# A change to a kernel

A Trainium2 kernel in raw Bass. Each change is traced through the code before it is run; then its result is given, and at the end why.

## The inputs

From the reference program:

~~~python
D_MODEL = 1024
BATCH = 1
SEQ = 128
DEPTH = 2
DEC_BATCH = 1
DEC_SEQ = 512
PAST_LEN = 128
GRID_W = 64
EPS = 1e-6
CONV_W = 512
CONV_K = 3
GLA_HEADS = 4
GLA_DK = 128
GLA_DV = 128
GLA_QK_W = GLA_HEADS * GLA_DK
GLA_W = GLA_HEADS * GLA_DV
GLA_RANK = 16
GLA_TAU = 16.0
GLA_CHUNK = 64
ATT_HEADS = 8
ATT_KV_HEADS = 2
ATT_GROUP = ATT_HEADS // ATT_KV_HEADS
HEAD_DIM = 64
ATT_W = ATT_HEADS * HEAD_DIM
KV_W = ATT_KV_HEADS * HEAD_DIM
WINDOW = 128
BLOCK = 128
ROPE_THETA = 10000.0
N_BRANCH = 3
BRANCH_W = 512
N_EXPERT_GROUPS = 4
EXPERTS_PER_GROUP = 4
N_EXPERTS = N_EXPERT_GROUPS * EXPERTS_PER_GROUP
TOP_K = 2
D_EXPERT = 256
SPLITS = (CONV_W, CONV_W, CONV_W, GLA_QK_W, GLA_QK_W, GLA_W, GLA_W, GLA_RANK, GLA_RANK, ATT_W, KV_W, KV_W, D_MODEL, D_MODEL, D_MODEL)
N_IN = sum(SPLITS)
NEG_INF = -1e30
kernel_name = "hybrid_diffusion_prefix_step"
_drawn_inputs = setup_inputs
def setup_inputs(seed: int = 0) -> dict:
    key = jax.random.key(seed)
    ks = jax.random.split(key, 27)
    D = D_MODEL
    def nrm(i, shape, scale):
        return jax.random.normal(ks[i], shape, jnp.float32) * scale
    return {
        "x_prompt": nrm(0, (BATCH, SEQ, D), 1.0),
        "x_sample": nrm(1, (DEC_BATCH, DEC_SEQ, D), 1.0),
        "state_gla": nrm(2, (DEC_BATCH, DEPTH, 2, GLA_HEADS, GLA_DK, GLA_DV), 0.5),
        "cache_k": nrm(3, (DEC_BATCH, DEPTH, PAST_LEN, ATT_KV_HEADS, HEAD_DIM), 1.0),
        "cache_v": nrm(4, (DEC_BATCH, DEPTH, PAST_LEN, ATT_KV_HEADS, HEAD_DIM), 1.0),
        "c": nrm(5, (DEC_BATCH, D), 1.0),
        "c_ctx": nrm(6, (D,), 1.0),
        "w_ada": nrm(7, (DEPTH, D, 6 * D), 0.5 * D ** -0.5),
        "b_ada": nrm(8, (DEPTH, 6 * D), 0.02),
        "norm1_g": 1.0 + nrm(9, (DEPTH, D), 0.02),
        "norm2_g": 1.0 + nrm(10, (DEPTH, D), 0.02),
        "w_in": nrm(11, (DEPTH, D, N_IN), D ** -0.5),
        "conv_w": nrm(12, (DEPTH, CONV_K, CONV_W), CONV_K ** -0.5),
        "gla_w_gate": nrm(13, (DEPTH, 2, GLA_RANK, GLA_QK_W), GLA_RANK ** -0.5),
        "gla_b_gate": 1.0 + nrm(14, (DEPTH, 2, GLA_QK_W), 0.5),
        "gla_norm_g": 1.0 + nrm(15, (DEPTH, GLA_W), 0.02),
        "attn_sink": nrm(16, (DEPTH, ATT_HEADS), 0.5),
        "w_branch": nrm(17, (DEPTH, N_BRANCH, BRANCH_W, D), BRANCH_W ** -0.5),
        "w_out": nrm(18, (DEPTH, D, D), D ** -0.5),
        "w_route_group": nrm(19, (DEPTH, D, N_EXPERT_GROUPS), D ** -0.5),
        "b_route_group": nrm(20, (DEPTH, N_EXPERT_GROUPS), 0.01),
        "w_route_expert": nrm(21, (DEPTH, D, N_EXPERTS), D ** -0.5),
        "b_route_expert": nrm(22, (DEPTH, N_EXPERTS), 0.01),
        "w_exp_gate": nrm(23, (DEPTH, N_EXPERTS, D, D_EXPERT), D ** -0.5),
        "w_exp_up": nrm(24, (DEPTH, N_EXPERTS, D, D_EXPERT), D ** -0.5),
        "w_exp_down": nrm(25, (DEPTH, N_EXPERTS, D_EXPERT, D), D_EXPERT ** -0.5),
        "final_norm_g": 1.0 + nrm(26, (D,), 0.02),
    }
def setup_inputs(seed=0):
    import zlib
    import numpy as np
    out = dict(_drawn_inputs(seed))
    spreads = {}
    factors = {'state_gla': 8.0,
     'cache_k': 3.459,
     'cache_v': 3.142,
     'norm2_g': 3.519,
     'gla_norm_g': 5.393,
     'attn_sink': 8.0,
     'b_route_group': 8.0,
     'b_route_expert': 8.0,
     'final_norm_g': 2.796}
    for name, (base, spread) in spreads.items():
        noise = np.random.default_rng([zlib.crc32(name.encode()), seed]).standard_normal(out[name].shape)
        drawn = base * np.exp(spread * noise) if base else spread * noise
        out[name] = jnp.asarray(drawn.astype(out[name].dtype))
    for name, factor in factors.items():
        out[name] = (out[name] * factor).astype(out[name].dtype)
    return out
~~~

## The kernel

This version passes the check below. Parts that the changes do not touch are left out, as marked.

~~~python
from contextlib import ExitStack
import numpy as np
import concourse.bass as bass
import concourse.mybir as mybir
F32 = mybir.dt.float32
F32R = mybir.dt.float32r
I32 = mybir.dt.int32
BF16 = mybir.dt.bfloat16
U32 = mybir.dt.uint32
ALU = mybir.AluOpType
ACT = mybir.ActivationFunctionType
AX = mybir.AxisListType
P = 128
DEPTH, D = 2, 1024
KC = D // P
SAMPLE, PROMPT = 512, 128
TOK = SAMPLE + PROMPT
TILES = TOK // P
PT = TILES - 1
# ... lines 20 to 22 left out
HEADS, DK, DV, CHUNK = 4, 128, 128, 64
# ... lines 24 to 26 left out
RANK, TAU = 16, 16.0
AH, KVH, HD = 8, 2, 64
# ... lines 29 to 34 left out
SET = 1
# ... lines 36 to 38 left out
ADA_BLOCKS = 6
ADA_PAIRS = ADA_BLOCKS // 2
ADA_TOP = 3 * 32 + 2
# ... lines 42 to 48 stand in the diff
         (1, 0): ("yA", 2), (1, 1): ("Q", 2), (1, 2): ("mA", 3), (1, 4): ("yA", 3),
         (2, 0): ("mA", 4), (2, 1): ("Q", 3), (2, 2): ("yA", 4), (2, 4): ("mA", 5),
# ... lines 51 to 57 left out
UNITS = len(ORDER)
U_OUT = UNIT["out", 0]
LRW = 3 * RANK
# ... lines 61 to 82 left out
    return 2 if ORDER[item[2]][0] in ("lr", "Q", "yC") else 1
N_BR = 3
RAW, SPL = 6, 3
# ... lines 86 to 93 left out
EXU = 12
ONEHOTS = 8
EARLY = 2
ROUND_UNITS = NE // 2 * EXU
CONST = {}
_at = 0
for _name, _n in (("ident", P), ("rot", P), ("iota", P), ("strip", 4 * P), ("fwd", CHUNK),
                  ("bwd", CHUNK), ("prio", NG), ("base", NE), ("tokid", 2 * TILES), ("cst", 2), ("thr", 4)):
# ... lines 102 to 108 stand in the diff
def shape_constants():
    t = np.zeros((P, CONST_COLS), np.float32)
    def put(name, v):
        a, n = CONST[name]
        t[:, a:a + n] = v
    r = np.arange(P)
    put("ident", np.eye(P))
    rot = np.zeros((P, P))
    half = HD // 4
    for m in range(P):
        rot[(m + half) if m % (2 * half) < half else (m - half), m] = -1.0 if m % (2 * half) < half else 1.0
# ... lines 120 to 125 stand in the diff
    strip[:, 3 * P:] = np.where(r[None, :] <= r[:, None], 0.0, -BIG)
    put("strip", strip)
    s, c = (r % CHUNK)[:, None], np.arange(CHUNK)[None, :]
    put("fwd", s <= c)
    put("bwd", s >= c)
# ... lines 131 to 145 left out
def build(nc, a, out_yp, out_ys, out_st, out_ck, out_cv):
    with ExitStack() as ctx:
        ctx.enter_context(nc.allow_non_contiguous_dma(reason="small vectors, one element per partition"))
        sems = []
        def sem(name):
            sems.append(ctx.enter_context(nc.semaphore(name)))
            return sems[-1]
# ... lines 153 to 156 left out
        def at(name, shape, dt, offset):
            return nc.alloc_sbuf_tensor_at(name, shape, dt, offset=offset)
# ... lines 159 to 164 left out
        ROW = 4 * TOK
        o_ht = room(2 * KC * ROW)
        o_yhi = room(12 * ROW)
        o_ylo = room(12 * ROW)
        o_w = room(2 * KC * ROW + 64)
        o_m = room(5 * ROW)
        raw = own("raw", [P, RAW, 1024])
        w_hi = own("w_hi", [P, SPL, 1024], F32R)
        w_lo = own("w_lo", [P, SPL, 1024], F32R)
        con = own("con", [P, CONST_RES])
        condT = own("condT", [P, KC, 2])
# ... lines 176 to 186 left out
        def C(name):
            c, n = CONST[name]
# ... lines 189 to 194 stand in the diff
        hT_lo = at("hT_lo", [P, KC, TOK], F32R, o_ht + KC * ROW)
        yT_hi = at("yT_hi", [P, 12, TOK], F32R, o_yhi)
        yT_lo = at("yT_lo", [P, 12, TOK], F32R, o_ylo)
        zT_hi = at("zT_hi", [P, KC, TOK], F32R, o_w)
        zT_lo = at("zT_lo", [P, KC, TOK], F32R, o_w + KC * ROW)
        x = at("x", [P, TILES, D], F32, o_yhi)
        gt = at("gt", [P, 2, D], F32, o_yhi + 8 * ROW)
        raw_more = at("raw_more", [P, EXU - RAW, 1024], F32, o_ylo)
        modA = at("modA", [P, 2, D], F32, o_ylo)
        modB = at("modB", [P, 2, D], F32, o_ylo + 8192)
        hbuf = at("hbuf", [P, 2, D], F32, o_ylo + 16384)
# ... lines 206 to 211 stand in the diff
        En = at("En", [P, 2, TOK], F32, o_w + 6 * ROW)
        osq = at("osq", [P, TILES, DV], F32, o_w + 6 * ROW)
        tv = at("tv", [P, TILES, P], F32, o_w + 8 * ROW)
        zb = at("zb", [P, 2, TOK], F32, o_w + 9 * ROW)
        sp_ = at("sp_", [P, 2, TOK], F32, o_w + 11 * ROW)
        E_ = at("E_", [P, 2, TOK], F32, o_w + 13 * ROW)
        upad = at("upad", [P, TOK + 4], F32, o_w + 15 * ROW)
# ... lines 219 to 308 left out
        ps = ctx.enter_context(nc.psum_tensor("ps", [P, 8, 512], F32))
        psf = ps[:, :, :].rearrange("p b c -> p (b c)")
        def pair(i, n=TOK, m=P):
            return psf[0:m, 1024 * i:1024 * i + n]
# ... lines 313 to 321 left out
        mod_d = nc.dram_tensor("mod_scratch", (2, ADA_BLOCKS, D), F32, kind="Internal").ap()
        x_d = nc.dram_tensor("x_scratch", (TOK, D), F32, kind="Internal").ap()
        h2_d = nc.dram_tensor("h2_scratch", (TOK, D), F32, kind="Internal").ap()
# ... lines 325 to 338 stand in the diff
        s_v, s_r, s_tv, s_lr = sem("v_ready"), sem("r_silu_ready"), sem("tv_ready"), sem("lr_ready")
        s_tvT, s_tvt = sem("tvT_copied"), sem("tv_turned")
        s_gqk, s_gz, s_gzb, s_gsp, s_gcb, s_gE, s_gin = (sem(n) for n in (
            "gla_q_k_copied", "gla_gate_logits", "gla_gate_biased", "gla_softplus", "gla_decay_sums", "gla_exps", "gla_qk_decayed"))
        s_gkT, s_gke, s_gatt, s_gam, s_gds, s_gst, s_go, s_gsq, s_gss, s_grs, s_gy, s_gyT = (sem(n) for n in (
            "gla_kend_transposed", "gla_kend_copied", "gla_scores", "gla_scores_masked", "gla_state_steps", "gla_states",
            "gla_out", "gla_squares", "gla_square_sums", "gla_rstd", "gla_y", "gla_y_transposed"))
        s_gyt = sem("gla_y_taken")
        s_st0 = [sem(f"state_loaded{i}") for i in range(2)]
        s_ya, s_yb, s_yc = sem("conv_y_ready"), sem("gla_y_ready"), sem("attn_y_ready")
        s_kraw, s_rot, s_rope, s_kt, s_kc, s_qc = (sem(n) for n in (
            "attn_raw_copied", "attn_rotated", "attn_roped", "attn_keys_turned", "attn_keys_copied", "attn_prompt_copied"))
        s_sc, s_sce, s_nm, s_ex, s_p, s_pt, s_pte, s_ao = (sem(n) for n in (
# ... lines 352 to 361 left out
        r_hi, r_lo, r_used = sem("expert_unit_hi"), sem("expert_unit_lo"), sem("expert_unit_used")
# ... lines 363 to 366 left out
        s_yg = [gather_sem(f"token_rows_loaded{i}") for i in range(TILES)]
        r_first, s_done = sem("first_row_weighed"), sem("layer_done")
        r_added = [sem(f"round_added{i}") for i in range(TILES)]
        s_fsd, s_fy = sem("final_root"), sem("final_ready")
        s_fg, s_out, s_sto = sem("final_gain_loaded"), sem("outputs_stored"), sem("states_stored")
# ... lines 372 to 381 left out
        def u_cols(u):
# ... lines 383 to 395 stand in the diff
            return SET + LANDED["unit", l, u]
# ... lines 397 to 422 left out
        def hold(eng):
            eng.sem_inc(s_held[eng.engine])
# ... lines 425 to 435 left out
        def score_bank(i, b):
            return ((0, 1), (1, 4))[b == PT][i]
        def ktiles(b):
            lo_, hi_ = span(b)
            return (hi_ - lo_) // P
# ... lines 441 to 449 stand in the diff
                    sp.wait_ge(s_split, SET + item[1] * UNITS + item[2] + 1)
                elif item[0] == "ada":
                    sp.wait_ge(s_ada, SET + (item[1] * ADA_PAIRS + item[2] // 2) * KC + item[3] + 1)
                else:
                    sp.wait_ge(s_mrow, SET + item[1] * ADA_PAIRS + item[2] + 1)
            def load_ada(item):
                _, l, b, k = item
                j = SLOT[item]
                sp.dma_start(raw[:, j, :], w_ada_u[ds(l * D + k * P, P), b * D:(b + 1) * D]).then_inc(s_raw[j], 16)
# ... lines 459 to 481 left out
            def load_unit(l, u):
                what, i = ORDER[u]
                slot, landed = raw[:, unit_slot(l, u), :], s_raw[unit_slot(l, u)]
                if what in ("v", "out"):
                    j = i % 4
                    dst = slot.rearrange("p (k n) -> p k n", k=2)
                    from_, col = (w_in_u, C_GV) if what == "v" else (w_out_u, 512 * (i // 4))
                    sp.dma_start(dst, from_[:, ds(l * KC + 2 * j, 2), col:col + 512]).then_inc(landed, 16)
                elif what == "lr":
                    dst = slot[:, 0:KC * LRW].rearrange("p (k n) -> p k n", k=KC)
                    sp.dma_start(dst[:, :, 0:2 * RANK], w_in_u[:, ds(l * KC, KC), C_LF:C_LF + 2 * RANK]).then_inc(landed, 16)
                    sp.dma_start(dst[:, :, 2 * RANK:], w_in_u[:, ds(l * KC, KC), C_LB:C_LB + RANK]).then_inc(landed, 16)
                elif what == "Q":
                    dst = slot.rearrange("p (k g n) -> p k g n", k=KC, g=KVH)
# ... lines 496 to 498 left out
                elif what == "yC":
                    for g in range(KVH):
                        dst = raw[HD * g:HD * (g + 1), unit_slot(l, u), 0:4 * P].rearrange("p (k n) -> p k n", k=4)
                        sp.dma_start(dst, w_br_c[:, (l * N_BR + 2) * KVH + g, :, i * P:(i + 1) * P]).then_inc(landed, 16)
                elif what in ("yA", "yB"):
                    dst = slot[:, 0:4 * P].rearrange("p (k n) -> p k n", k=4)
                    b = 0 if what == "yA" else 1
                    sp.dma_start(dst, w_br_u[:, ds(l * 12 + 4 * b, 4), i * P:(i + 1) * P]).then_inc(landed, 16)
                else:
                    col = {"tv": C_TV, "q": C_GQ, "k": C_GK, "r": C_GR, "K": C_TK, "c": C_AC, "h": C_AH, "b": C_AB,
                           "mA": C_MA, "mB": C_MB, "mC": C_MC}[what] + i * P
                    dst = slot.rearrange("p (k n) -> p k n", k=KC)
                    sp.dma_start(dst, w_in_u[:, ds(l * KC, KC), col:col + P]).then_inc(landed, 16)
# ... lines 512 to 533 stand in the diff
                now = rounds_now(sp, l)
                sp.wait_ge(s_split, SET + (l + 1) * UNITS)
                if l + 1 < DEPTH:
                    sp.wait_ge(s_mrow, SET + (l + 1) * ADA_PAIRS + 1)
# ... lines 538 to 541 left out
                with sp.Fori(0, now) as r:
                    g = (done + r) * ROUND_UNITS
                    def load(turn, j, e, q):
                        sp.wait_ge(r_lo, SET + g + turn * EXU + j + 1)
                        dst = raw_slot(j % EXU)
                        if q < 4:
                            c = (l * NE + e) * KC + 2 * q
                            dst = dst.rearrange("p (k i f) -> p k i f", k=2, i=2)
# ... lines 550 to 568 left out
            for t in range(TILES):
                sp.wait_ge(s_fy, SET + t + 1)
                dst = out_ys[0, t * P:(t + 1) * P, :] if t < PT else out_yp[0]
                sp.dma_start(dst, x[:, t, :]).then_inc(s_out, 16)
# ... lines 573 to 575 left out
        def _(pool):
            set_semaphores(pool, 1)
            nc.gpsimd.memset(info[:, :], 0).then_inc(s_init, 1)
            def split(l, u):
                slot, hi, lo = unit_slot(l, u), hi_of(ring_of(u)), lo_of(ring_of(u))
                n = u_cols(u)
# ... lines 582 to 588 stand in the diff
                nc.gpsimd.tensor_tensor(lo[:, 0:n], raw[:, slot, 0:n], hi[:, 0:n].bitcast(F32),
                                        ALU.subtract).then_inc(s_split, 1)
            for l in range(DEPTH):
                if l:
                    before = rounds_before(pool, l)
                    pool.wait_ge(r_used, SET + SPL + before * ROUND_UNITS)
# ... lines 595 to 598 left out
                done = rounds_before(pool, l)
# ... lines 600 to 603 left out
                with pool.Fori(0, now) as r:
# ... lines 605 to 621 left out
                    for t in range(TILES):
                        for k in range(2):
                            hold(pool)
                            nc.gpsimd.indirect_dma_start(
                                out=yg[:, t, k, :], out_offset=None, in_=ye_d,
                                in_offset=bass.IndirectOffsetOnAxis(ap=pos[:, k, t:t + 1].bitcast(U32), axis=0)).then_inc(s_yg[t], 16)
        @block.scalar
# ... lines 629 to 642 stand in the diff
                act.drain()
                A(sd[:, t:t + 1], ss[:, t:t + 1], ACT.Sqrt, bias=eps, scale=1.0 / D).then_inc(done_, 1)
# ... lines 645 to 647 left out
            def store_mod(l, p):
                act.wait_ge(s_mrow, SET + l * ADA_PAIRS + p + 1)
                rows_ = mod_d.rearrange("g b (c n) -> g (b c) n", c=2)
                for g in range(2):
                    act.dma_start(rows_[g, 4 * p:4 * p + 4, :], mrow[g:P:32, :]).then_inc(s_mst, 16)
# ... lines 653 to 668 stand in the diff
                        wait_added(t, before)
                        root(t, s_sd)
# ... lines 671 to 673 left out
                act.dma_start(ckd[:, :], a["cache_k"].rearrange("b l p k d -> p (b l) (k d)")[:, l, :]).then_inc(s_lay2, 16)
# ... lines 675 to 683 stand in the diff
                def used(what, i):
                    return SET + l * UNITS + UNIT[what, i] + 1
# ... lines 686 to 692 left out
                def gla_softplus(h):
                    hh = l * HEADS + h
                    for d in range(2):
                        act.wait_ge(s_gzb, SET + hh * 2 + d + 1)
# ... lines 697 to 703 left out
                def gla_exps(h):
                    hh = l * HEADS + h
                    for d in range(2):
                        act.wait_ge(s_gcb, SET + hh * 2 + d + 1)
                        A(E_[:, d, :], cb[:, d, :], ACT.Exp, scale=1.0 / TAU)
                        A(En[:, d, :], cb[:, d, :], ACT.Exp, scale=-1.0 / TAU).then_inc(s_gE, 1)
# ... lines 710 to 714 left out
                def gla_k(h):
# ... lines 716 to 718 left out
                    nc.scalar.copy(in_two(ks[:, :]), two(2)).then_inc(s_gqk, 1)
                def gla_r(h):
                    act.wait_ge(s_used, used("r", h))
                    if h:
                        act.wait_ge(s_yb, SET + l * HEADS + h)
                    A(in_two(rgT[:, :]), two(3), ACT.Silu).then_inc(s_r, 1)
                act.wait_ge(s_used, used("lr", 0))
                nc.scalar.copy(in_two(lrT[:, :]), two(3, LRW)).then_inc(s_lr, 1)
                act.wait_ge(s_used, used("tv", 0))
                nc.scalar.copy(in_two(tvT[:, :]), two(2)).then_inc(s_tvT, 1)
                gla_state_loads(0)
# ... lines 730 to 741 stand in the diff
                for h in range(HEADS):
                    hh = l * HEADS + h
                    for d in range(2):
                        act.wait_ge(s_gkT, SET + hh * 2 + d + 1)
                        nc.scalar.copy(zb[:, d, :], pair(2 + d)).then_inc(s_gke, 1)
                    act.wait_ge(s_used, used("c", h))
                    if h:
                        act.wait_ge(s_cu, SET + l * 4 + h)
                    nc.scalar.copy(in_two(csb[:, :]), two(2)).then_inc(s_cc, 1)
# ... lines 751 to 837 left out
                for n in range(KC):
# ... lines 839 to 842 left out
                    for i, what in enumerate(("mB", "mC")):
# ... lines 844 to 850 left out
                        A(in_two(sg[:, i, :]), two(merge_pair(n, 2 * i)), ACT.Sigmoid).then_inc(s_sig, 1)
                        if n == KC // 2 and i == 0:
                            store_mod(l, 1)
                act.wait_ge(s_used, SET + l * UNITS + U_OUT)
                if l == 0:
                    act.dma_start(x[:, 0:PT, :], xs).then_inc(s_xload, 16)
                    act.dma_start(x[:, PT, :], a["x_prompt"][0]).then_inc(s_xload, 16)
                else:
                    act.dma_start(x[:, :, :], x_d.rearrange("(t p) d -> p t d", p=P)).then_inc(s_xload, 16)
# ... lines 860 to 866 stand in the diff
                    if t >= 2:
                        act.wait_ge(s_rl, SET + l * TILES + t - 1)
                    nc.scalar.copy(h2T[:, t % 2, :, :], pair(t % 2, 1024).rearrange("p (k n) -> p k n", k=KC)).then_inc(s_h2T, 1)
# ... lines 870 to 876 left out
                load_mod(gt, 5, s_gtl)
                copy_h2(PT)
                act.wait_ge(s_gx, SET + l + 1)
                A(gex[:, :, :], gex[:, :, :], ACT.Exp)
# ... lines 881 to 887 stand in the diff
                hold(act)
                with act.Fori(0, now) as r:
                    act.wait_ge(r_added[TILES - 1], SET + done + r)
                    g = done + r
                    def half(turn, j):
                        act.wait_ge(s_rawx[j % EXU], SET + (g * (NE // 2) + turn + j // EXU + 1) * 32)
                        act.wait_ge(r_used, SET + g * ROUND_UNITS + turn * EXU + j + 1)
                        nc.scalar.copy(w_hi[:, j % SPL, :], raw_slot(j % EXU)).then_inc(r_hi, 1)
                    def turned_rows(turn, e):
                        act.wait_ge(r_T, SET + g * NE + turn * 2 + e + 1)
                        nc.scalar.copy(xT_hi[:, e % 2, :, :], pair(0, 1024).rearrange("p (k n) -> p k n", k=KC)).then_inc(r_Thi, 1)
# ... lines 899 to 939 left out
        def _(dve):
            dve.sem_inc(r_lo, EXU)
# ... lines 942 to 944 left out
            def norm_tile(l, which, t):
# ... lines 946 to 948 left out
                        dve.wait_ge(s_h2s[t % 2], SET + 16 * (l * tiles_of(t) + t // 2))
# ... lines 950 to 959 stand in the diff
                    V.tensor_tensor(hT_lo[:, :, t * P:(t + 1) * P], pair(2 + t % 2, 1024).rearrange("p (k n) -> p k n", k=KC),
                                    hT_hi[:, :, t * P:(t + 1) * P].bitcast(F32), ALU.subtract).then_inc(s_hT, 1)
                def add_rows(l, p):
                    pairs = l * ADA_PAIRS + p
# ... lines 964 to 970 stand in the diff
                        dve.drain()
                        ins = V.scalar_tensor_tensor(mrow[r, :], mrow[r, :], 1.0, raw[r, j, 512:], ALU.add, ALU.mult)
                    ins.then_inc(s_mrow, 1)
                def first_norm(t):
# ... lines 975 to 985 stand in the diff
                    hT_low(t)
# ... lines 987 to 992 left out
                    V.memset(attm[d][:, :, :], 0.0)
# ... lines 994 to 1000 stand in the diff
                dve.drain()
                def gate_bias(h):
                    for d in range(2):
                        dve.wait_ge(s_gz, SET + (l * HEADS + h) * 2 + d + 1)
                        V.tensor_scalar(in_two(zb[:, d, :]), two(d), b_gate[:, d, h:h + 1], None, ALU.add).then_inc(s_gzb, 1)
# ... lines 1006 to 1088 left out
                def gla_y(h):
# ... lines 1090 to 1092 left out
                    V.scalar_tensor_tensor(rgT[:, :], pair(0), g_norm[:, h:h + 1], rgT[:, :], ALU.mult, ALU.mult).then_inc(s_gyt, 1)
                    dve.drain()
                    V.tensor_copy(yT_hi[:, 4 + h, :], rgT[:, :])
                    dve.drain()
                    V.tensor_tensor(yT_lo[:, 4 + h, :], rgT[:, :], yT_hi[:, 4 + h, :].bitcast(F32), ALU.subtract).then_inc(s_yb, 1)
                gate_bias(0)
                decay_sums(0)
                decayed(0)
                for h in range(HEADS):
                    masked_scores(h)
                    states(h)
                    conv_u(h)
# ... lines 1105 to 1202 left out
                for hf in range(2):
                    for t in range(TILES):
# ... lines 1205 to 1209 left out
                        if t < PT:
                            dve.wait_ge(s_out_tile, SET + (l * 2 + hf) * PT + t + 1)
                        else:
                            dve.wait_ge(s_used, SET + l * UNITS + U_OUT + 4 * (hf + 1))
# ... lines 1214 to 1216 left out
                        if hf:
                            dve.wait_ge(s_sd, SET + (l * 2 + 1) * TILES + t + 1)
# ... lines 1219 to 1225 stand in the diff
                                b_rt[:, :].rearrange("p (o n) -> p o n", o=1).broadcast_to([P, TILES, NG + NE]), ALU.add)
# ... lines 1227 to 1294 left out
                done = rounds_before(dve, l)
                now = rounds_now(dve, l)
                hold(dve)
                with dve.Fori(0, now) as r:
# ... lines 1299 to 1337 left out
                    def turned_hidden(turn, e):
                        src = ps[:, 6, 256 * (e % 2):256 * (e % 2) + 256].rearrange("p (k n) -> p k n", k=2)
# ... lines 1340 to 1385 left out
        def _(pe):
            pe.sem_inc(r_used, SPL)
            set_semaphores(pe, 4)
            mm = nc.tensor.matmul
            tr = nc.tensor.transpose
            def passes(ring):
                return ((hi_of(ring), 0), (hi_of(ring), 1), (lo_of(ring), 0))
            def feature(l, what, n, b, act_pair, nk=KC, m=P, chunk0=0):
                u = UNIT[what, n]
                ring = ring_of(u)
# ... lines 1396 to 1402 left out
            def tokens(l, what, n, act_pair, bank, tile_done=None):
                u, j = UNIT[what, n], n % 4
                ring = ring_of(u)
                pe.wait_ge(s_split, SET + l * UNITS + u + 1)
                for kk in range(2):
                    k = 2 * j + kk
                    cols = slice(512 * kk, 512 * kk + 512)
                    for t in range(TILES):
                        for i, (w, h) in enumerate(passes(ring)):
                            ins = mm(ps[:, bank(t), :], act_pair[h][:, k, t * P:(t + 1) * P], w[:, cols],
                                     start=(k == 0 and i == 0), stop=(k == KC - 1 and i == 2))
                        if tile_done is not None and k == KC - 1 and t < PT:
                            ins.then_inc(tile_done, 1)
                ins.then_inc(s_used, 1)
            def ada_quad(l, p, k):
# ... lines 1418 to 1422 left out
                for c in range(4):
                    rows_ = raw[:, SLOT["ada", l, 2 * p + c // 2, k], 512 * (c % 2):512 * (c % 2) + 512]
# ... lines 1425 to 1432 stand in the diff
                    pe.wait_ge(s_info, SET + l)
# ... lines 1434 to 1442 stand in the diff
                        pe.wait_ge(s_hT, SET + l * TILES + t - 1)
# ... lines 1444 to 1450 stand in the diff
                        for c in range(2):
                            ins = mm(ps[:, 2 * d + c, 0:HT], w_gate[r, h * DK:(h + 1) * DK], lrT[r, HT * c:HT * (c + 1)], start=True, stop=True)
                        ins.then_inc(s_gz, 1)
                def gla_scores(h):
                    hh = l * HEADS + h
                    for d in range(2):
                        pe.wait_ge(s_gin, SET + hh * 2 + d + 1)
# ... lines 1458 to 1464 stand in the diff
                        if h and d == 0:
                            pe.wait_ge(s_gyt, SET + hh)
                        elif h:
# ... lines 1468 to 1490 left out
                def gla_out(h):
# ... lines 1492 to 1494 left out
                    for t in range(TILES):
                        dst = ps[:, 4 + t // 4, (t % 4) * DV:(t % 4 + 1) * DV]
# ... lines 1497 to 1510 left out
                def gla_turn(h):
                    hh = l * HEADS + h
                    pe.wait_ge(s_gy, SET + hh + 1)
                    for t in range(TILES):
                        ins = tr(psf[:, t * P:(t + 1) * P], yb[:, t, :], ident)
                    ins.then_inc(s_gyT, 1)
                feature(l, "lr", 0, 3, hT, m=LRW)
# ... lines 1518 to 1523 stand in the diff
                feature(l, "k", 0, 2, hT)
                pe.wait_ge(s_gqk, SET + l * 2 * HEADS + 1)
# ... lines 1526 to 1535 stand in the diff
                    hh = l * HEADS + h
                    gla_scores(h)
                    pe.wait_ge(s_gke, SET + hh * 2 + 1)
                    feature(l, "c", h, 2, hT)
# ... lines 1540 to 1542 left out
                    if h + 1 < HEADS:
# ... lines 1544 to 1546 left out
                        pe.wait_ge(s_gzb, SET + hh * 2 + 4)
# ... lines 1548 to 1610 left out
                def weigh(p, b):
# ... lines 1612 to 1619 left out
                    for j, v in enumerate(vals):
                        for i in range(KVH):
                            o = HD * i
                            dst = ps[o:o + HD, 4, 0:P] if b == PT else ps[o:o + HD, 5, b * P:(b + 1) * P]
# ... lines 1624 to 1732 left out
                done = rounds_before(pe, l)
# ... lines 1734 to 1803 left out
    ins = {n: nc.dram_tensor(f"in_{n}", v.shape, F32, kind="ExternalInput").ap() for n, v in arrays.items()}
# ... lines 1805 to 1808 left out
~~~

## The check

Each version is built for the chip and then run in the instruction-level simulator with its race detector on. The run must end, and the outputs must be finite and agree with the reference within bounds. A version can fail by a data race, a semaphore race, a deadlock, NaN or inf, wrong values, a read of memory that it has not written, or a refusal by the build. The simulator fills memory that was never written with NaN and refuses most reads of bytes that still belong to an earlier tile. The race detector takes semaphore waits and drains, with what follows from them, as order. Queue order serves between TensorE's matmuls and transposes, except in the row-tile case below; on another engine it does not order a compute instruction's write after an earlier compute instruction's read, whatever the distance. It also counts as data races, when nothing orders them, two engines on one PSUM bank and 32-partition quadrant, reads included; two matmuls from different row tiles of one tiling mode into one bank and quadrant; and two Pool instructions in which different Q7 cores both read or both write the same 16 partitions, the cores being counted from each operand's start partition. A wait on an engine's compute instruction covers its earlier compute instructions. Most reads of SBUF or PSUM bytes last written under another tensor's name are refused, padding included.

## Change 1, to the kernel above

~~~diff
--- before.py
+++ after.py
@@ -42,7 +42,7 @@
 HEAD_OF = [g * (AH // KVH) + c for c in range(AH // KVH) for g in range(KVH)]
 GLA_UNITS = [(w, h) for h in range(HEADS) for w in (
     (("c", h), ("h", h)) + ((("q", h + 1), ("k", h + 1), ("r", h + 1)) if h + 1 < HEADS else (("K", 0),)) + (("b", h),))]
-ORDER = [("lr", 0), ("tv", 0), ("q", 0), ("k", 0)] + [("v", j) for j in range(4)] + [("r", 0)]
+ORDER = [("v", j) for j in range(4)] + [("lr", 0), ("tv", 0), ("q", 0), ("k", 0), ("r", 0)]
 ORDER += [w for w, h in GLA_UNITS]
 PAIRS = AH // KVH
 DENSE = {(0, 0): ("mA", 1), (0, 1): ("Q", 1), (0, 2): ("yA", 1), (0, 4): ("mA", 2),
@@ -102,7 +102,7 @@
     CONST[_name] = (_at, _n)
     _at += _n
 CONST_RES = _at
-for _name, _n in (("cos", SAMPLE), ("sin", SAMPLE), ("tri", P), ("ones", P)):
+for _name, _n in (("cos", SAMPLE), ("sin", SAMPLE), ("tri", P), ("ones", P), ("sel", 2 * P)):
     CONST[_name] = (_at, _n)
     _at += _n
 CONST_COLS = _at
@@ -120,6 +120,7 @@
     put("rot", rot)
     put("tri", (r[:, None] < r[None, :]).astype(np.float32))
     put("ones", 1.0)
+    put("sel", np.repeat((r % 32)[:, None] == np.arange(2)[None, :], P, 1))
     put("iota", r[None, :])
     strip = np.zeros((P, 4 * P))
     strip[:, 0:P] = np.where(r[None, :] >= r[:, None], 0.0, -BIG)
@@ -189,6 +190,8 @@
             return con[:, c:c + n]
         ident, rot, iota, strip = (C(n) for n in ("ident", "rot", "iota", "strip"))
         tri_in = at("tri_in", [P, 2 * P], F32, o_ht)
+        sel = at("sel", [P, 2, P], F32, o_ht + 8 * P)
+        crow = at("crow", [2 * KC, P], F32, o_ht + 16 * P)
         eps = C("cst")[:, 0:1]
         one = C("cst")[:, 1:2]
         hT_hi = at("hT_hi", [P, KC, TOK], F32R, o_ht)
@@ -206,6 +209,8 @@
         junk = at("junk", [P, D], F32, o_ylo + 24576)
         mrow = at("mrow", [P, 512], F32, o_m + 8192)
         w_more = at("w_more", [P, 2, 1024], F32R, o_m)
+        w_v3 = at("w_v3", [P, 2, 1024], F32R, o_w + 32768)
+        w_lr = at("w_lr", [P, 2, KC * LRW], F32R, o_w + 4 * ROW)
         otmp = at("otmp", [P, 2, 512], F32, o_ht + 8192)
         v_sb = at("v_sb", [P, HEADS, TILES, DV], F32, o_w)
         cb = at("cb", [P, 2, TOK], F32, o_w + 4 * ROW)
@@ -325,14 +330,16 @@
         zA_d = nc.dram_tensor("merge_scratch", (KC * P, TOK), F32, kind="Internal").ap()
         ye_d = nc.dram_tensor("expert_scratch", (NE * SLOTS, D), F32, kind="Internal").ap()
         s_held = {e.engine: sem(f"held_{i}") for i, e in enumerate((nc.sync, nc.gpsimd, nc.scalar, nc.vector, nc.tensor))}
-        s_x0, s_c0 = sem("x_loaded_first"), sem("cond_loaded")
+        s_x0, s_c0 = [sem(f"x_loaded_first{i}") for i in range(2)], sem("cond_loaded")
+        s_bc, s_modc = sem("mod_rows_spread"), sem("mod_rows_copied")
+        s_vt = sem("v_tile_projected")
         s_out_tile = sem("projected_tile")
         s_const, s_init, s_cond = sem("consts_loaded"), sem("init_done"), sem("cond_ready")
         s_raw = [sem(f"raw_loaded{i}") for i in range(RAW)]
         s_rawx = [sem(f"raw_expert_loaded{i}") for i in range(EXU)]
         s_lay, s_lay2, s_lay3 = sem("layer_rows_loaded"), sem("layer_consts_loaded"), sem("rope_table_loaded")
         s_ada, s_mrow = sem("ada_unit_used"), sem("mod_row_ready")
-        s_mst, s_bank = sem("mod_row_stored"), sem("first_bank_cleared")
+        s_mst = sem("mod_row_stored")
         s_modl, s_xsav, s_xload, s_gtl = sem("mod_loaded"), sem("x_saved"), sem("x_loaded"), sem("gate_loaded")
         s_split, s_used = sem("unit_split"), sem("unit_used")
         s_sd, s_h, s_hps, s_hhi, s_hT = sem("norm_root"), sem("h_ready"), sem("h_transposed"), sem("hT_hi_ready"), sem("hT_ready")
@@ -383,13 +390,13 @@
             what = ORDER[u][0]
             return {"lr": KC * LRW, "yA": 4 * P, "yB": 4 * P, "yC": 4 * P}.get(what, 1024)
         def ring_of(u):
-            return {UNITS - 2: SPL, UNITS - 1: (UNITS - 5) % SPL}.get(u, u % SPL)
+            return {3: SPL + 1, 4: SPL + 2, UNITS - 2: SPL, UNITS - 1: (UNITS - 5) % SPL}.get(u, u % SPL)
         def ring_before(u):
             return UNITS - 5 if u == UNITS - 1 else u - SPL
         def hi_of(ring):
-            return w_hi[:, ring, :] if ring < SPL else w_more[:, 0, :]
+            return w_hi[:, ring, :] if ring < SPL else (w_more, w_v3, w_lr)[ring - SPL][:, 0, :]
         def lo_of(ring):
-            return w_lo[:, ring, :] if ring < SPL else w_more[:, 1, :]
+            return w_lo[:, ring, :] if ring < SPL else (w_more, w_v3, w_lr)[ring - SPL][:, 1, :]
         def unit_slot(l, u):
             return SLOT["unit", l, u]
         def unit_landed(l, u):
@@ -441,9 +448,12 @@
         @block.sync
         def _(sp):
             set_semaphores(sp, 0)
+            for g, c in ((0, a["c"][0, :]), (1, a["c_ctx"])):
+                sp.dma_start(crow[g:2 * KC:2, :], c.rearrange("(k p) -> k p", p=P)).then_inc(s_c0, 16)
             sp.dma_start(con[:, :], a["table"][:, 0:CONST_RES]).then_inc(s_const, 16)
-            tri_at = CONST["tri"][0]
+            tri_at, sel_at = CONST["tri"][0], CONST["sel"][0]
             sp.dma_start(tri_in[:, :], a["table"][:, tri_at:tri_at + 2 * P]).then_inc(s_const, 16)
+            sp.dma_start(sel[:, :, :].rearrange("p g n -> p (g n)"), a["table"][:, sel_at:sel_at + 2 * P]).then_inc(s_const, 16)
             sp.wait_ge(s_init, SET + 1)
             def wait_free(item):
                 if item[0] == "unit":
@@ -512,22 +522,29 @@
             for l in range(DEPTH):
                 if l:
                     done = rounds_before(sp, l)
-                if l:
-                    sp.wait_ge(r_lo, SET + EXU + done * ROUND_UNITS)
-                    hold(sp)
-                    for dst, b in ((modB, 0), (modA, 1)):
-                        for g in range(2):
-                            sp.dma_start(dst[:, g, :], mod_d[g:g + 1, b, :].broadcast_to([P, D])).then_inc(s_modl, 16)
                 for i, item in enumerate(ITEMS[l]):
                     if i >= RAW:
                         wait_free(ITEMS[l][i - RAW])
+                    elif l:
+                        sp.wait_ge(r_lo, SET + done * ROUND_UNITS + i + 1)
+                        hold(sp)
                     if item[0] == "ada":
                         load_ada(item)
                     elif item[0] == "rows":
                         load_rows(item)
                     else:
                         load_unit(l, item[2])
-                    if i == (2 * KC if l == 0 else RAW - 1):
+                    if l and i == RAW - 1:
+                        sp.wait_ge(s_yg[1], 32 * done)
+                        hold(sp)
+                        for dst, b in ((modB, 0), (modA, 1)):
+                            for g in range(2):
+                                sp.dma_start(dst[:, g, :], mod_d[g:g + 1, b, :].broadcast_to([P, D])).then_inc(s_modl, 16)
+                    if l == 0 and i == 2 * KC + 4:
+                        for t in range(TILES):
+                            src = a["x_sample"][0, t * P:(t + 1) * P, :] if t < PT else a["x_prompt"][0]
+                            sp.dma_start(x[:, t, :], src).then_inc(s_x0[int(t >= 2)], 16)
+                    if i == (2 * KC + 4 if l == 0 else RAW - 1):
                         load_small(l)
                 sp.wait_ge(s_info, SET + l + 1)
                 done = rounds_before(sp, l)
@@ -582,7 +599,7 @@
                 pool.wait_ge(s_raw[slot], unit_landed(l, u))
                 if ring_of(u) == SPL:
                     pool.wait_ge(s_z, SET + (l + 1) * KC)
-                elif u >= SPL:
+                elif u > 4:
                     pool.wait_ge(s_used, SET + l * UNITS + ring_before(u) + 1)
                 nc.gpsimd.tensor_copy(hi[:, 0:n], raw[:, slot, 0:n])
                 pool.drain()
@@ -629,14 +646,10 @@
         def _(act):
             set_semaphores(act, 2)
             A = nc.scalar.activation
-            for g, c in ((0, a["c"][0, :]), (1, a["c_ctx"])):
-                act.dma_start(condT[:, :, g:g + 1], c.rearrange("(k p o) -> p k o", p=P, o=1)).then_inc(s_c0, 16)
             xs = a["x_sample"].rearrange("b (t p) d -> p (b t) d", p=P)
-            act.dma_start(x[:, 0:PT, :], xs).then_inc(s_x0, 16)
-            act.dma_start(x[:, PT, :], a["x_prompt"][0]).then_inc(s_x0, 16)
-            act.wait_ge(s_const, SET + 32)
             act.wait_ge(s_c0, SET + 32)
-            A(condT[:, :, :], condT[:, :, :], ACT.Silu).then_inc(s_cond, 1)
+            A(crow[:, :], crow[:, :], ACT.Silu).then_inc(s_cond, 1)
+            act.wait_ge(s_const, SET + 48)
             def root(t, done_):
                 act.drain()
                 A(junk[:, :], x[:, t, :], ACT.Square, accum_out=ss[:, t:t + 1])
@@ -653,16 +666,19 @@
             def load_mod(dst, b, loaded):
                 for g in range(2):
                     act.dma_start(dst[:, g, :], mod_d[g:g + 1, b, :].broadcast_to([P, D])).then_inc(loaded, 16)
-            act.wait_ge(s_x0, SET + 32)
             act.drain()
             for l in range(DEPTH):
                 if l == 0:
                     for t in range(TILES):
+                        act.wait_ge(s_x0[int(t >= 2)], SET + (32 if t < 2 else 48))
                         root(t, s_sd)
-                    store_mod(0, 0)
-                    act.wait_ge(s_mst, SET + 32)
-                    load_mod(modB, 0, s_modl)
-                    load_mod(modA, 1, s_modl)
+                        if t == 0:
+                            act.wait_ge(s_bc, SET + 1)
+                            nc.scalar.copy(modA[:, 0, :], pair(1, D)).then_inc(s_modc, 1)
+                        elif t == 1:
+                            act.wait_ge(s_bc, SET + 2)
+                            nc.scalar.copy(modB[:, 1, :], pair(2, D)).then_inc(s_modc, 1)
+                            nc.scalar.copy(modA[:, 1, :], pair(3, D)).then_inc(s_modc, 1)
                 else:
                     before = rounds_before(act, l)
                     for t in range(TILES):
@@ -675,9 +691,18 @@
                 for d in range(2):
                     act.dma_start(w_gate[2 * RANK * d:2 * RANK * d + RANK, :], a["gla_w_gate"].rearrange(
                         "l d r n -> (l d r) n")[ds(l * 2 * RANK + d * RANK, RANK), :]).then_inc(s_lay2, 16)
+                def copy_v(t):
+                    if t < PT:
+                        act.wait_ge(s_vt, SET + l * PT + t + 1)
+                    else:
+                        act.wait_ge(s_used, SET + l * UNITS + 4)
+                    nc.scalar.copy(v_sb[:, :, t, :], ps[:, t % PT, :].rearrange("p (h n) -> p h n", h=HEADS)).then_inc(s_v, 1)
                 for t in range(TILES):
                     act.wait_ge(s_hps, SET + l * 2 * TILES + t + 1)
                     nc.scalar.copy(hT_hi[:, :, t * P:(t + 1) * P], pair(2 + t % 2, 1024).rearrange("p (k n) -> p k n", k=KC)).then_inc(s_hhi, 1)
+                    if t:
+                        copy_v(t - 1)
+                copy_v(PT)
                 act.wait_ge(s_hT, SET + (l + 1) * TILES)
                 if l:
                     act.wait_ge(s_xsav, SET + 16 * l)
@@ -730,12 +755,9 @@
                 gla_softplus(0)
                 gla_q(0)
                 gla_k(0)
-                gla_exps(0)
                 act.wait_ge(s_tvt, SET + l + 1)
                 nc.scalar.copy(tv[:, :, :], pair(3).rearrange("p (t n) -> p t n", n=P)).then_inc(s_tv, 1)
-                act.wait_ge(s_used, used("v", 3))
-                for t in range(TILES):
-                    nc.scalar.copy(v_sb[:, :, t, :], ps[:, t, :].rearrange("p (h n) -> p h n", h=HEADS)).then_inc(s_v, 1)
+                gla_exps(0)
                 gla_r(0)
                 act.wait_ge(s_tv, SET + l + 1)
                 act.dma_start(out_cv[0, ds(l, 1)].rearrange("l p k d -> p (l k d)"), tv[:, PT, :]).then_inc(s_out, 16)
@@ -860,7 +882,7 @@
                 load_mod(gt, 2, s_gtl)
                 load_mod(modB, 3, s_modl)
                 store_mod(l, 2)
-                act.wait_ge(s_mst, SET + 32 * (l * ADA_PAIRS + 3))
+                act.wait_ge(s_mst, SET + 32 * (l * ADA_PAIRS + 2))
                 load_mod(modA, 4, s_modl)
                 def copy_h2(t):
                     act.wait_ge(s_hps, SET + (l * 2 + 1) * TILES + t + 1)
@@ -881,7 +903,7 @@
                 A(e21[:, :, :], e21[:, :, :], ACT.Exp).then_inc(s_gxe, 1)
                 if l + 1 < DEPTH:
                     store_mod(l + 1, 0)
-                    act.wait_ge(s_mst, SET + 32 * ((l + 1) * ADA_PAIRS + 1))
+                    act.wait_ge(s_mst, SET + 32 * (l + 1) * ADA_PAIRS)
                 act.wait_ge(s_info, SET + l + 1)
                 done = rounds_before(act, l)
                 now = rounds_now(act, l)
@@ -950,10 +972,13 @@
                 V.scalar_tensor_tensor(hbuf[:, t % 2, :], x[:, t, :], rstd[:, t:t + 1], modA[:, gl(t), :], ALU.mult, ALU.mult)
                 dve.drain()
                 V.tensor_tensor(hbuf[:, t % 2, :], hbuf[:, t % 2, :], modB[:, gl(t), :], ALU.add).then_inc(s_h, 1)
-            V.memset(ps[:, 0, :], 0.0).then_inc(s_bank, 1)
-            dve.wait_ge(s_const, SET + 32)
+            V.memset(ps[:, 0, :], 0.0)
+            dve.wait_ge(s_const, SET + 48)
             V.tensor_copy(tri_b[:, :], tri_in[:, :])
             V.tensor_copy(tok_b[:, :, :], C("tokid").rearrange("p (t i) -> p t i", i=2))
+            dve.drain()
+            dve.wait_ge(s_cond, SET + 2)
+            V.tensor_copy(condT[:, :, :], ps[:, 1, 0:2 * KC].rearrange("p (k g) -> p k g", g=2)).then_inc(s_cond, 1)
             for l in range(DEPTH):
                 def hT_low(t):
                     dve.wait_ge(s_hhi, SET + l * TILES + t + 1)
@@ -964,7 +989,8 @@
                     j = SLOT["rows", l, p]
                     dve.wait_ge(s_ada, SET + KC * (pairs + 1))
                     dve.wait_ge(s_raw[j], SET + LANDED["rows", l, p])
-                    dve.wait_ge(s_mst, SET + 32 * pairs)
+                    if pairs > 1:
+                        dve.wait_ge(s_mst, SET + 32 * (pairs - 1))
                     ins = V.tensor_tensor(mrow[0:ADA_TOP, :], ps[0:ADA_TOP, ada_bank(l, p), :], raw[0:ADA_TOP, j, 0:512], ALU.add)
                     if p != 1:
                         r = slice(64, ADA_TOP) if p == 0 else slice(0, 34)
@@ -975,11 +1001,16 @@
                     dve.wait_ge(s_sd, SET + l * 2 * TILES + t + 1)
                     V.reciprocal(rstd[:, t:t + 1], sd[:, t:t + 1])
                     dve.drain()
-                    if t == 0:
-                        dve.wait_ge(s_modl, SET + 16 * 8 * l + 64)
+                    if t == 0 and l:
+                        dve.wait_ge(s_modl, SET + 16 * 8 * l)
+                    if t in (0, PT) and l == 0:
+                        dve.wait_ge(s_modc, SET + (1 if t == 0 else 3))
                     norm_tile(l, 0, t)
                 if l == 0:
                     add_rows(0, 0)
+                    dve.wait_ge(s_bc, SET + 1)
+                    V.tensor_copy(modB[:, 0, :], pair(0, D))
+                    dve.drain()
                 first_norm(0)
                 first_norm(1)
                 for t in range(TILES):
@@ -994,7 +1025,8 @@
                 V.memset(scanm[:, :], 1.0)
                 dve.drain()
                 V.memset(scanm[:, 0:TOK:CHUNK], 0.0)
-                dve.wait_ge(s_mst, SET + 32 * (l * ADA_PAIRS + 1))
+                if l:
+                    dve.wait_ge(s_mst, SET + 32 * l * ADA_PAIRS)
                 for z in (0, SAMPLE + 1, SAMPLE + 2, TOK + 3):
                     V.memset(upad[:, z:z + 1], 0.0)
                 dve.wait_ge(s_lay2, SET + (l + 1) * 16 * LAY2)
@@ -1219,7 +1251,7 @@
                             V.reciprocal(rstd[:, t:t + 1], sd[:, t:t + 1])
                             dve.drain()
                             if t == 0:
-                                dve.wait_ge(s_modl, SET + 16 * 8 * (l + 1))
+                                dve.wait_ge(s_modl, SET + 16 * 8 * l + 64)
                             norm_tile(l, 1, t)
                 dve.wait_ge(s_rl, SET + (l + 1) * TILES)
                 V.tensor_tensor(lgt[:, :, :], ps[:, 4, 0:TILES * 32].rearrange("p (t n) -> p t n", n=32)[:, :, 0:NG + NE],
@@ -1425,8 +1457,10 @@
                     ins = mm(ps[32 * c:32 * c + 2, ada_bank(l, p), :], condT[:, k, :], rows_, start=(k == 0), stop=(k == KC - 1))
                 ins.then_inc(s_ada, 1)
             hT, yT, zT = (hT_hi, hT_lo), (yT_hi, yT_lo), (zT_hi, zT_lo)
-            pe.wait_ge(s_const, SET + 32)
+            pe.wait_ge(s_const, SET + 48)
             pe.wait_ge(s_cond, SET + 1)
+            tr(ps[:, 1, 0:2 * KC], crow[:, :], ident[0:2 * KC, 0:2 * KC]).then_inc(s_cond, 1)
+            pe.wait_ge(s_cond, SET + 3)
             pe.wait_ge(s_init, SET + 1)
             for l in range(DEPTH):
                 if l:
@@ -1434,9 +1468,30 @@
                     before = rounds_before(pe, l)
                     pe.wait_ge(r_yo, SET + before * NE)
                 if l == 0:
-                    pe.wait_ge(s_bank, SET + 1)
                     for k in range(KC):
                         ada_quad(0, 0, k)
+                    pe.wait_ge(s_mrow, SET + 1)
+                    for g in range(2):
+                        for c in range(4):
+                            r = slice(32 * c, 32 * c + 2)
+                            ins = mm(ps[:, 4 * g + c, :], sel[r, g, :], mrow[r, :], start=True, stop=True)
+                        ins.then_inc(s_bc, 1)
+                    pe.wait_ge(s_modc, SET + 3)
+                def v_tile(t):
+                    pe.wait_ge(s_hT, SET + l * TILES + t + 1)
+                    if t == 0:
+                        pe.wait_ge(s_split, SET + l * UNITS + 4)
+                    if t == PT:
+                        pe.wait_ge(s_v, SET + l * TILES + 1)
+                    for j in range(4):
+                        for kk in range(2):
+                            for q, (w, h) in enumerate(passes(ring_of(j))):
+                                ins = mm(ps[:, t % PT, :], hT[h][:, 2 * j + kk, t * P:(t + 1) * P], w[:, 512 * kk:512 * kk + 512],
+                                         start=(j == 0 and kk == 0 and q == 0), stop=(j == 3 and kk == 1 and q == 2))
+                    if t < PT:
+                        ins.then_inc(s_vt, 1)
+                    else:
+                        ins.then_inc(s_used, 4)
                 for t in range(TILES):
                     pe.wait_ge(s_h, SET + l * 2 * TILES + t + 1)
                     if t >= 2:
@@ -1444,7 +1499,9 @@
                     for k in range(KC):
                         ins = tr(psf[:, 1024 * (2 + t % 2) + k * P:1024 * (2 + t % 2) + (k + 1) * P], hbuf[:, t % 2, k * P:(k + 1) * P], ident)
                     ins.then_inc(s_hps, 1)
-                pe.wait_ge(s_hT, SET + (l + 1) * TILES)
+                    if t:
+                        v_tile(t - 1)
+                v_tile(PT)
                 def gate_logits(h):
                     for d in range(2):
                         r = slice(2 * RANK * d, 2 * RANK * d + RANK)
@@ -1458,7 +1515,7 @@
                         if d:
                             pe.wait_ge(s_r, SET + hh + 1)
                         elif h == 0:
-                            pe.wait_ge(s_v, SET + (l + 1) * TILES)
+                            pe.wait_ge(s_gqk, SET + l * 2 * HEADS + 2)
                         for t in range(TILES):
                             ins = tr(psf[:, 1024 * (2 + d) + t * P:1024 * (2 + d) + (t + 1) * P], sp_[:, d, t * P:(t + 1) * P], ident)
                         ins.then_inc(s_gkT, 1)
@@ -1518,6 +1575,7 @@
                 feature(l, "tv", 0, 2, hT)
                 pe.wait_ge(s_lr, SET + l + 1)
                 pe.wait_ge(s_lay2, SET + (l + 1) * 16 * LAY2)
+                pe.wait_ge(s_v, SET + (l + 1) * TILES)
                 gate_logits(0)
                 feature(l, "q", 0, 3, hT)
                 pe.wait_ge(s_tvT, SET + l + 1)
@@ -1526,10 +1584,6 @@
                 for t in range(TILES):
                     ins = tr(psf[:, 3072 + t * P:3072 + (t + 1) * P], tvT[:, t * P:(t + 1) * P], ident)
                 ins.then_inc(s_tvt, 1)
-                pe.wait_ge(s_gzb, SET + l * 2 * HEADS + 2)
-                pe.wait_ge(s_gqk, SET + l * 2 * HEADS + 2)
-                for j in range(4):
-                    tokens(l, "v", j, hT, lambda t: t)
                 pe.wait_ge(s_tv, SET + l + 1)
                 feature(l, "r", 0, 3, hT)
                 for h in range(HEADS):
~~~

### Trace

1. Hunks in order.
- `ORDER` puts v0..v3 at units 0..3, lr at 4, tv at 5.
- The constants gain `sel`, 256 columns.
- New tensors `sel` and `crow` alias `o_ht`. `w_v3` sits at `o_w + 32768` and `w_lr` at `o_w + 4*ROW`.
- Semaphores: `s_x0` is split in two, `s_bc`, `s_modc` and `s_vt` are new, and `s_bank` is gone.
- `ring_of` gives unit 3 ring SPL+1 and unit 4 ring SPL+2.
- SP loads crow, sel and x, and for l=1 waits per slot. Pool's reuse wait becomes `u > 4`.
- ACT applies Silu to crow, copies the spread mod rows, and copies v per tile. The `s_mst` and `s_modl` counts shift.
- DVE copies condT from bank 1 and modB from pair(0). Its `s_mst` wait before the `upad` memsets now exists only for l > 0.
- PE transposes crow, spreads mrow with `sel`, and runs `v_tile` inside the norm loop.

2. Start values of `s_cond`. With SET=1, ACT's Silu brings it to 2, PE's `tr` waits for 2 and brings it to 3, DVE waits `SET + 2` = 3 and brings it to 4, and PE waits `SET + 3` = 4. Each wait has one possible source. DVE's memset of bank 0 precedes its `dve.drain()` and the last increment, so the removed `s_bank` is replaced. The transpose takes crow [16,128] to [128,16] with a 16x16 identity. Row 2k+g matches `"p (k g) -> p k g"`.

3. Does the spread give the right rows? `mrow` holds four 512-column pieces at partitions 0, 32, 64 and 96, two rows (g) each. `sel[r, g, :]` is [2,128] with ones in row g, so bank 4g+c receives piece c of g on all partitions. For g=0, banks 0,1 are block 0 (modB) and 2,3 are block 1 (modA). For g=1, they are 4,5 and 6,7. The copies use pair(0) for modB[0], pair(1) for modA[0], pair(2) for modB[1] and pair(3) for modA[1], which all agree. The four row tiles write four different banks, so no row-tile conflict arises. PE waits `s_modc, SET + 3` before transposing into banks 4..7. DVE's read of pair(0) precedes `s_h`, which PE waits for before `v_tile(0)` touches bank 0.

4. Are crow, sel and tri_in overwritten while in use? They fill `o_ht` bytes 0..2560 under hT_hi. The first hT_hi write is ACT's copy after `s_hps`, which follows PE's reads on its queue. DVE's tri_in read lies before `s_h`. This is ordered.

5. Mod counts.
- In l=0, ACT issues 4 loads (block 3 and block 4, two each), and DVE waits `16*8*0 + 64`.
- In l=1, SP adds 64, making 128, and the wait is 16*8 = 128. The second half waits 192.
- `s_mst` gets 32 from each of (0,1), (0,2) and (1,0). ACT waits 64 after (0,2) and 96 after (1,0), which is 32*(l+1)*3. All sums match.

6. v tiles and PSUM. `v_tile(t)` writes bank t % 4, so tiles 0..3 take banks 0..3 and tile 4 reuses bank 0 after `s_v, SET + l*TILES + 1`. The transposes use banks 4..7. ACT's `copy_v(t-1)` follows its hT_hi copy of t, and PE's `v_tile(t-1)` follows its transposes of t, so neither waits backwards. `s_used` rises by 4 at tile 4, and Pool's unit 5 (ring 2) waits `ring_before(5)+1` = 3, met then. `s_split >= SET+4` needs units 0..3, none of which waits on `s_used`. No cycle appears. `gate_logits(0)` writes banks 0..3 only after `s_v` reaches all TILES.

7. Where does `w_lr` lie? ROW = 2560, so it covers `o_w` bytes 10240..13312, the start of `cb`. v_sb ends at 10240. cb is written by `decay_sums`, which follows `gate_bias`, which waits `s_gz` from PE after `feature(l, "lr", ...)`. Closed by that wait.

8. Where does `w_v3` lie? [P,2,1024] of 4 bytes is 8192 bytes, so `o_w` 32768..40960, with its lo half at 36864..40960. Neighbours:
- `sp_` covers 28160..33280.
- `E_` covers 33280..38400.
- `upad` covers 38400..40976.

`sp_` and `E_` are written by ACT in the gate chain after `s_gzb`, hence after PE's gate matmuls, which follow every v tile. Those two are ordered.

9. Who writes `upad` first? DVE, by
`for z in (0, SAMPLE + 1, SAMPLE + 2, TOK + 3): V.memset(upad[:, z:z + 1], 0.0)`.
- z=0 is byte 38400, which is column (38400-36864)/4 = 384 of `w_v3[:, 1, :]`.
- z=513 is byte 40452, which is column 897.
- z=514 is column 898.
- z=643 is byte 40972, past the tensor.

Unit 3 has ring SPL+1, and `u_cols` for v is 1024, so Pool writes all those columns. `v_tile` reads them for j=3 in the pass `(lo_of(ring), 0)`: kk=0 takes columns 0..511 (384 included), and kk=1 takes 512..1023 (897 and 898 included).

10. Is the memset held behind the last `v_tile`? On DVE it comes after the loop of `hT_low(t)`, t=0..4, then the memsets of attm and scanm with a drain. The latest printed evidence it has of PE is `dve.wait_ge(s_hhi, SET + l*TILES + 5)`. That follows ACT's copy of tile 4, which follows `s_hps` for t=4. PE's queue at that point is: transposes of tile 4 (increment `s_hps`), then `v_tile(3)`, then `v_tile(4)`. So DVE knows only `v_tile(0..2)` to be complete.

11. Run l=0, tile 4. DVE's `hT_low(4)` increments `s_hT` to SET+5, the value `v_tile(4)` waits for. From there DVE proceeds to the memsets while PE runs 24 matmuls of 512 columns for tile 4, the last ones reading w_v3 lo. The wait just before the `upad` loop is under `if l:`, and it concerns `s_mst`, so it says nothing about PE's v reads in either layer. `s_lay2` comes after the memset. DVE's memset writes bytes that PE reads, and no semaphore orders them.

12. Could the left-out lines 987 to 992 close it? They are unchanged, so they cannot name `s_vt`. A wait there on `s_v` would have blocked the old code, where `s_v` followed DVE's own `s_gzb`. A wait on `s_used` is not shown. The verdict rests on the printed lines. In the old order the v units used w_hi/w_lo outside `o_w`, so the memset had no such partner.

13. Remaining places. The x loads count 32 for tiles 0,1 and 48 for the other three, matching ACT's waits. The l=1 mod loads into `o_ylo` wait `s_yg[1], 32 * done`, after Pool's gathers. `s_gkT` for h=0 reuses pair(2) after ks is copied (`s_gqk` ... + 2). The `if pairs > 1` wait of `32*(pairs-1)` matches the dropped first store, and PE's read of mrow for pair 0 is covered by DVE's `s_bc` and `s_modc` waits.

14. Weighing. The builder has no printed reason to refuse, and no wait cycle was found. The overlap of `upad` with the lo half of `w_v3` is unordered in both layers and on every schedule, because no chain exists. Were the memset to land first, the same fault could show as a read of bytes written under another name or as wrong v values, but the missing order is the root. The forecast is a data race between DVE's `upad` memset and PE's `v_tile(3)`/`v_tile(4)` reads of `w_v3`.

Verdict before the run: it fails with a data race (chance of passing: 7 in 100).

### Result

The version read memory that it had not written, or went out of bounds.

~~~text
RuntimeError: Attempt to read data for sbuf tensor w_v3_82 (id: 39) accessed memory that's potentially conflicting with
  - upad_93 (line 159, 
~~~

## Trying a fix

Steps 9 to 11 found this fault: the message, cut after `line 159,`, names `w_v3_82` as read and `upad_93` as the conflict. DVE's `upad` memset needs a wait for `v_tile(PT)` in both layers; its `ins.then_inc(s_used, 4)` supplies count `SET + l * UNITS + 4`.

~~~diff
--- before.py
+++ after.py
@@ -1028,4 +1028,5 @@
                 if l:
                     dve.wait_ge(s_mst, SET + 32 * l * ADA_PAIRS)
+                dve.wait_ge(s_used, SET + l * UNITS + 4)
                 for z in (0, SAMPLE + 1, SAMPLE + 2, TOK + 3):
                     V.memset(upad[:, z:z + 1], 0.0)
~~~

The wait holds every `upad` memset until the last v matmul has read `w_v3`. It closes no printed cycle: `v_tile(PT)` needs `s_hT`, already given by DVE, and one `copy_v`, which needs only PE. Each layer's first four units give the count. What remains is a second fault hidden behind this one, above all in layer 1, where Pool fills `w_v3` and `w_lr` early and the round tensors' places are left out. Chance of passing: 77 in 100.

The patched version passed the check.

The run confirms that the wait on `s_used` closes the fault and that no hidden fault fails the check; nothing was run on a chip. The patch cures: `SET + l * UNITS + 4` is reached only with the last matmul of `v_tile(PT)`. It gives up the overlap of the `upad` memsets with `v_tile(3)` and `v_tile(4)`.

## Why change 1 failed

The deciding rule comes from the check: most reads of bytes last written under another tensor's name are refused, and an order between two engines has to come from semaphore waits or drains. Before change 1 the v units used `w_hi` and `w_lo`, outside `o_w`, so the early memset met no v weights.

A chip could be harmed: the Trainium skill's architecture page calls unsynced concurrent access a real hazard. When the memset lands first, three v columns each lose the low-order weight parts of one of their eight 128-row chunks, likely a small silent error; not run.

The trace in hindsight. Step 14 forecast the wrong kind of failure. It wrote "Were the memset to land first, the same fault could show as a read of bytes written under another name", then ranked the race above it because "the missing order is the root". It never asked which access comes first in time.

Step 11 held part of the answer. The last `hT_low` before DVE's memsets carries the increment that releases `v_tile(4)`. That tile's 24 matmuls reach the j=3 low passes near their end, so the memset very probably precedes those reads; for the refusal it must precede the low passes of `v_tile(3)` too, which DVE does not know complete either.

"On every schedule" is true of the missing order, but not of how the checker reports it. The byte sums in step 9 and the queue order in step 10 hold.

To carry over. When a buffer is moved onto bytes that another tensor initialises early, compare every first write of the neighbours, pad memsets included, with the last read under the new name. If the foreign write is likely to land first, this checker may refuse the read, as it did here, rather than report a race.
